# A change to a kernel

A Trainium2 kernel in Tile. Each change is traced through the code before it is run; then its result is given, and at the end why.

## The inputs

From the reference program:

~~~python
D_MODEL = 1024
BATCH = 1
SEQ = 128
DEPTH = 2
DEC_BATCH = 1
DEC_SEQ = 512
PAST_LEN = 128
GRID_W = 64
HEAD_DIM = 64
N_HEADS_NA = 8
N_HEADS_RWKV = 8
N_HEADS_DIFF = 8
D_NA = N_HEADS_NA * HEAD_DIM
D_RWKV = N_HEADS_RWKV * HEAD_DIM
D_DIFF = N_HEADS_DIFF * 2 * HEAD_DIM
NA_KH = 8
NA_KW = 16
DECAY_LORA = 64
ICL_LORA = 64
GATE_LORA = 128
P_RWKV = 3 * D_RWKV + DECAY_LORA + ICL_LORA + GATE_LORA
P_EVEN = 3 * D_NA + P_RWKV
RWKV_SPLITS = (D_RWKV, 2 * D_RWKV, 3 * D_RWKV, 3 * D_RWKV + DECAY_LORA, 3 * D_RWKV + DECAY_LORA + ICL_LORA)
D_FF = -(-(8 * D_MODEL) // (3 * 256)) * 256
N_EVEN = (DEPTH + 1) // 2
N_ODD = DEPTH // 2
Q_BLOCK = 128
ROPE_F = HEAD_DIM // 4
ROPE_BASE = 10000.0
NORM_EPS = 1e-6
GN_EPS = 64e-5
kernel_name = "hybrid_diffusion_na_rwkv7_diffattn_step"
~~~

The reference program's inputs, by name, type and shape:

~~~text
x_prompt: float32 [1, 128, 1024]
x_sample: float32 [1, 512, 1024]
c: float32 [1, 1024]
cache_na_k: float32 [1, 1, 128, 8, 64]
cache_na_v: float32 [1, 1, 128, 8, 64]
state_rwkv: float32 [1, 1, 2, 8, 64, 64]
cache_diff_k: float32 [1, 1, 128, 8, 128]
cache_diff_v: float32 [1, 1, 128, 8, 128]
c_ctx: float32 [1024]
w_ada: float32 [2, 1024, 6144]
b_ada: float32 [2, 6144]
norm_mix: float32 [2, 1024]
norm_ffn: float32 [2, 1024]
norm_final: float32 [1024]
w_in_even: float32 [1, 1024, 3328]
w_out_even: float32 [1, 1024, 1024]
na_rpb: float32 [1, 8, 15, 31]
rw_mu: float32 [1, 2, 1792]
rw_w0: float32 [1, 2, 512]
rw_w2: float32 [1, 2, 64, 512]
rw_a0: float32 [1, 2, 512]
rw_a2: float32 [1, 2, 64, 512]
rw_kk: float32 [1, 512]
rw_ka: float32 [1, 512]
rw_bonus: float32 [1, 2, 8, 64]
rw_g2: float32 [1, 128, 512]
rw_lnw: float32 [1, 512]
rw_lnb: float32 [1, 512]
w_qkv_diff: float32 [1, 1024, 3072]
w_out_diff: float32 [1, 1024, 1024]
diff_lam_q: float32 [1, 2, 64]
diff_lam_k: float32 [1, 2, 64]
diff_subln: float32 [1, 128]
ffn_w1: float32 [2, 1024, 2816]
ffn_w3: float32 [2, 1024, 2816]
ffn_w2: float32 [2, 2816, 1024]
~~~

## The kernel

This version passes the check below. Parts that the changes do not touch are left out, as marked.

~~~python
import math
from contextlib import ExitStack
import numpy as np
import concourse.bass as bass
import concourse.tile as tile
from concourse import mybir
from concourse._compat import with_exitstack
F32 = mybir.dt.float32
F32R = mybir.dt.float32r
I32 = mybir.dt.int32
AF = mybir.ActivationFunctionType
ALU = mybir.AluOpType
AX = mybir.AxisListType
PSUM = bass.MemoryType.PSUM
P = 128
D = 1024
KT = D // P
TS = 512
TP = 128
T = TS + TP
HT = T // 2
GW = 64
NFF = 22
# ... lines 24 to 29 stand in the diff
NEG = -1.0e30
NORM_EPS = 1e-6
GN_EPS = 64e-5
LAM_INIT = 0.8 - 0.6 * math.exp(-0.3 * 1)
CDEC = math.exp(-0.5)
RPW = 64
NA_TILES = ((0, 2), (0, 3), (1, 3), (2, 2))
NA_KIND = (0, 1, 1, 2)
NA_COFF = (16, 0, 0, 0)
NA_MW = (256, 384, 256)
# ... lines 40 to 42 left out
for _n, _w in (("norm", 40), ("bada", 96), ("mu", 28), ("w0", 8), ("a0", 8), ("kk", 4), ("ka", 4),
               ("lnw", 4), ("lnb", 4), ("bon", 8), ("c", 16), ("sub", 1)):
    SMALL[_n] = (_o, _w)
    _o += _w
# ... lines 47 to 53 stand in the diff
NCONST = _o
NKEEP = CONST["ind8"][0]
def bc(ap, pos, n):
    l = [list(x) for x in ap.ap]
    l.insert(pos, [0, n])
    return bass.AP(ap.tensor, ap.offset, l)
@with_exitstack
def tile_backbone(ctx: ExitStack, tc: tile.TileContext, I, O, stop=99):
    nc = tc.nc
    V, A, G, PE, SY = nc.vector, nc.scalar, nc.gpsimd, nc.tensor, nc.sync
    const = ctx.enter_context(tc.tile_pool(name="const", bufs=1))
    SM = ctx.enter_context(tc.tile_pool(name="SM", bufs=4))
    uid = [0]
    def nm(s):
        uid[0] += 1
        return f"{s}{uid[0]}"
    cur = {"lo": V}
    def unit(shape, dt=F32, name="u"):
        return cur["u"].tile(shape, dt, tag="u", name=nm(name))
    def tmp(shape, dt=F32, name="t", pool=None):
        return (pool or cur["t"]).tile(shape, dt, tag="t", name=nm(name))
# ... lines 75 to 84 left out
    def cv(n):
        o, w = CONST[n]
        return cst[:, o:o + w] if o < NKEEP else cur["cst"][:, o - NKEEP:o - NKEEP + w]
    ident, e0, gm = cv("ident"), cv("e0"), cv("gm")
# ... lines 89 to 92 left out
    def ps1(pool, name="ps"):
        return pool.tile([P, 512], F32, tag="ps", name=nm(name))
    def ps2(pool, name="pp"):
        return pool.tile([P, 2, 512], F32, tag="pp", name=nm(name))
    def pair(pool, name="pr"):
        return [ps1(pool, name), ps1(pool, name)]
    def hv(ap, h):
        return ap[:, HT * h:HT * h + HT]
    cs = const.tile([P, KT, 32], F32, name="cs")
    G.memset(cs, 0.0)
    A.activation(cs[:, :, 0:2], sv("c").rearrange("p (k s) -> p k s", s=2), AF.Silu)
# ... lines 104 to 117 stand in the diff
        pt = ps1(pool, "pt")
        for j in range(4):
            PE.transpose(pt[:, 128 * j:128 * j + 128], sb[:, 128 * j:128 * j + 128], ident)
        V.tensor_reduce(out=ada[l][:, 4 * n:4 * n + 4, :],
                        in_=pt.rearrange("p (j g m) -> p j m g", j=4, g=4)[:, :, 0:2, :], axis=AX.X, op=ALU.add)
        b = sv("bada")[:, 48 * l + 4 * n:48 * l + 4 * n + 4]
        V.tensor_tensor(ada[l][:, 4 * n:4 * n + 4, :], ada[l][:, 4 * n:4 * n + 4, :], bc(b, 2, 2), ALU.add)
    def ada_gain(l, which):
        i = 2 * l + which
# ... lines 127 to 146 stand in the diff
        hh, hl = [], []
        for u in range(KT // 2):
            a = unit([P, 2, T], F32R, "hh")
            b = unit([P, 2, T], F32R, "hl")
# ... lines 151 to 165 left out
    fill = [None]
    class later:
        def __enter__(self):
            if fill[0] is not None:
                self.at = tc.cur_priority
                tc.cur_priority = fill[0]
        def __exit__(self, *a):
            if fill[0] is not None:
                fill[0] = tc.cur_priority
                tc.cur_priority = self.at
    def load_w(src, kn, cols):
        at = tc.cur_priority
        tc.cur_priority = max(0, at - AHEAD[0])
        raw = cur["wr"].tile([P, kn * cols], F32, tag="wr", name=nm("wr"))
        n = kn * cols
        SY.dma_start(raw[:, 0:n], src)
        wh = cur["ws"].tile([P, kn * cols], F32R, tag="wh", name=nm("wh"))
        wl = cur["ws"].tile([P, kn * cols], F32R, tag="wl", name=nm("wl"))
        A.copy(wh[:, 0:n], raw[:, 0:n])
        cur["lo"].tensor_tensor(wl[:, 0:n], raw[:, 0:n], wh[:, 0:n], ALU.subtract)
        tc.cur_priority = at
        return (wh[:, 0:n].rearrange("p (k c) -> p k c", k=kn), wl[:, 0:n].rearrange("p (k c) -> p k c", k=kn))
# ... lines 188 to 190 left out
        pr = cur["p"].tile([P, 2, 512], F32, tag=tag, name=nm("pp"))
# ... lines 192 to 198 left out
    def proj(ws, hh, hl, pp, halves=(0, 1)):
# ... lines 200 to 208 left out
    def resid(xk, pp, gate, m, halves=(0, 1), nx=None):
# ... lines 210 to 283 left out
        acc = tmp([P, T], name="acc")
# ... lines 285 to 293 left out
        pss = ps2(pp, "pss")
# ... lines 295 to 297 left out
        r4 = rsqrt4(pss[:, 0, 0:160], NORM_EPS, 1.0 / D)
        pr = ps2(pp, "pr")
# ... lines 300 to 302 left out
    def ffn(l, hh, hl, xs, nx):
        gate = ada[l][:, 40:48, :]
        with tc.tile_pool(name=f"xf{l}", bufs=6, reuse_waits="tile") as X:
# ... lines 306 to 330 left out
            for m in range(KT - LAST):
                down(m, (0, 1))
            for h in range(2):
                for m in range(KT - LAST, KT):
# ... lines 335 to 342 stand in the diff
    def lpool(st, name, bufs, **kw):
        return st.enter_context(tc.tile_pool(name=name, bufs=bufs, reuse_waits="tile", **kw))
    def prio(n):
        tc.cur_priority = n
    with tc.tile_pool(name="c0", bufs=1) as c0:
        rst = ExitStack()
        UA = rpool(rst, "UA", 8)
        cur["u"] = UA
        with ExitStack() as st:
            pp = lpool(st, "ppi", 2, space=PSUM)
# ... lines 353 to 362 stand in the diff
            dbg("d_h", hh[3].bitcast(F32))
# ... lines 364 to 371 stand in the diff
        V.tensor_scalar(muc, muc, -1.0, 1.0, op0=ALU.mult, op1=ALU.add)
        w0h = c0.tile([P, 8], F32, name="w0h")
# ... lines 374 to 383 left out
        G.memset(zt, 1.0)
        G.memset(zt.rearrange("p (c t) -> p c t", t=64)[:, :, 0], 0.0)
        lora = c0.tile([P, T], F32, name="lora")
        glo = c0.tile([P, T], F32, name="glo")
# ... lines 388 to 399 stand in the diff
            ps = ps1(pp, "pj")
            k = 0
# ... lines 402 to 409 stand in the diff
            ws = halves(I["w_in_u"][ti])
            u = tmp([P, T], name="us")
            uv = u[:, 0:TS].rearrange("p (r c) -> p c r", r=8)
            ps = half_proj(ws, 0)
            A.copy(uv[:, 0:40, :], ps[:, 0:HT].rearrange("p (c r) -> p c r", r=8))
            yield 3.2
# ... lines 416 to 451 stand in the diff
            V.tensor_scalar(glo, glo, 0.5, 0.5, op0=ALU.mult, op1=ALU.add)
        def qk_proj(which, p):
            t = tmp([P, T], name="qk")
            ws = halves(I["w_in_qk"][4 * which + p])
            for h in range(2):
# ... lines 457 to 484 stand in the diff
            for _ in gen:
# ... lines 486 to 493 stand in the diff
        for h in range(8):
# ... lines 495 to 498 left out
                         bass.AP(w.tensor, w.offset + 7 * 48, [[720, 16], [-48, 8], [1, 384]]))
# ... lines 500 to 505 stand in the diff
        def rev(ap):
# ... lines 507 to 510 left out
        BXB = 3
# ... lines 512 to 515 left out
        St = [[c0.tile([P, 2, P], F32, name=nm("S")) for _ in range(2)] for _ in range(2)]
        for g in range(2):
            for j in range(2):
# ... lines 519 to 530 stand in the diff
            for d in range(2):
# ... lines 532 to 536 left out
                th = tmp([P, T], name="th", pool=TE)
# ... lines 538 to 540 left out
                pa = pair(qe, "pa")
# ... lines 542 to 544 left out
                at = tmp([P, T], name="at", pool=TE)
                for h in range(2):
                    A.activation(hv(at, h if d == 0 else 1 - h), fl(pa[h][:, 0:HT]), AF.Tanh, scale=0.5,
                                 bias=a0h[:, 4 * d + p:4 * d + p + 1])
# ... lines 549 to 558 stand in the diff
                V.tensor_scalar(kt, at, sv("ka")[:, p:p + 1], kac[:, p:p + 1], op0=ALU.mult, op1=ALU.add)
                V.tensor_tensor(kt, kt, fl(kTp), ALU.mult)
                bon = sv("bon")[:, 4 * d + p:4 * d + p + 1]
                if d == 0:
                    V.tensor_scalar_mul(bs, kt, bon)
                else:
# ... lines 565 to 571 stand in the diff
                else:
                    kk3, r3 = (bass.AP(x.tensor, x[:, :].offset + T - 1, [list(x[:, :].ap[0]), [-64, NCH], [-1, 64]])
                               for x in (kkp, rTp))
                V.tensor_tensor(BX[d][:, :, d, :], c64(at), PI3, ALU.mult)
                V.tensor_tensor(BX[d][:, :, 1 - d, :], c64(kt), PI3, ALU.mult)
# ... lines 577 to 585 stand in the diff
                        pscr = ps1(qe, "psc")
                        for j in range(n):
                            PE.matmul(pscr[:, 128 * j:128 * j + 128], lhsT=BX[d][HS[h], c + j],
                                      rhs=KR[d][HS[h], c + j], start=True, stop=True)
                        pv = pscr[:, 0:128 * n].rearrange("p (c t) -> p c t", t=128)
                        V.tensor_tensor(Am[d][:, h, c:c + n, :], pv[:, :, 0:64], bc(mk[:, 0:64], 1, n), ALU.mult)
                        V.tensor_tensor(Bm[d][:, h, c:c + n, :], pv[:, :, 64:128], bc(mk[:, 64:128], 1, n), ALU.mult)
                for q in range(2):
# ... lines 594 to 609 stand in the diff
            ai, mi = (x.rearrange("p c a t -> p (c a t)")[0:nb, 0:1024] for x in (ai_, mi_))
            SY.dma_start(mi, I["eye"][0:nb, :])
# ... lines 612 to 614 left out
            for j in range(31):
# ... lines 616 to 619 left out
                V.tensor_tensor(t3, bc(ai[:, rows, jj], 2, w), bc(mi[:, jj, cols], 1, jj), ALU.mult)
# ... lines 621 to 632 stand in the diff
                uvd = UV[d].rearrange("p (b e) f -> p b e f", e=2)
                for b0 in (0, 4):
                    pv = ps1(qe, "pvt")
# ... lines 636 to 641 left out
            AXV = role("BX", [P, NCH, P], BXB)
            for i0 in range(0, NCH, 4):
                n = min(4, NCH - i0)
                px = ps1(qe, "pax")
                for d in range(2):
                    for j in range(n):
                        for h in range(2):
                            c = chunk(d, i0 + j)
                            PE.matmul(px[OWN[d], 128 * j + 64 * h:128 * j + 64 * h + 64], lhsT=Am[d][OTH[d], h, c, :],
                                      rhs=UV[d][OTH[d], c, HS[h]], start=True, stop=True, skip_group_check=True)
                A.copy(AXV[:, i0:i0 + n].rearrange("p c f -> p (c f)"), px[:, 0:128 * n])
            for d in range(2):
                for q in range(2):
# ... lines 655 to 662 stand in the diff
            f_, g_ = slice(0, 32), slice(32, 64)
# ... lines 664 to 670 stand in the diff
                    for d in range(2):
                        PE.matmul(pm[GR[d], 32 * c:32 * c + 32], lhsT=Am[d][FR[d], h, c, g_],
# ... lines 673 to 679 stand in the diff
                    for d in range(2):
                        PE.matmul(pm[FR[d], 32 * c:32 * c + 32], lhsT=Q1[GR[d], h * NCH + c],
# ... lines 682 to 688 stand in the diff
                s = St[g][i % 2]
# ... lines 690 to 722 left out
                for d in range(2):
# ... lines 724 to 727 left out
                    for h in range(2):
                        PE.matmul(py[HS[h], 64 * d:64 * d + 64], lhsT=UV[d][:, cs_[d], HS[h]],
                                  rhs=Bm[d][:, h, cs_[d], :], start=zero, stop=True, skip_group_check=True)
# ... lines 731 to 744 stand in the diff
                V.tensor_tensor(c64(y)[:, c0_:c0_ + n, :], AXV[:, c0_:c0_ + n, 0:64], yr, ALU.add)
# ... lines 746 to 751 left out
            for h in range(2):
# ... lines 753 to 776 stand in the diff
            V.scalar_tensor_tensor(out=y, in0=y, scalar=sv("lnb")[:, p:p + 1], in1=vTp, op0=ALU.add, op1=ALU.add)
# ... lines 778 to 801 stand in the diff
            G.memset(z128, 0.0)
            def softmax_rows(sps, bm, n):
                s = tmp([P, 512], name="s", pool=TN)
                mx = SM.tile([P, 2], F32, tag="mx", name=nm("mx"), bufs=8)
                V.tensor_tensor_reduce(out=s[:, 0:n], in0=sps, in1=bm, scale=-0.125, scalar=1.0e38, op0=ALU.add,
                                       op1=ALU.min, accum_out=mx[:, 0:1])
                sm = SM.tile([P, 2], F32, tag="sm", name=nm("sm"), bufs=8)
# ... lines 809 to 814 stand in the diff
                st = tmp([P, 512], name="st", pool=TN)
# ... lines 816 to 831 stand in the diff
                    bt = N.tile([P, 8, 48], F32, tag="bt", name=nm("bt"))
                    SY.dma_start(bt.rearrange("p r c -> p (r c)"), dbt[h])
                    G.tensor_scalar_mul(bt, bt, 8.0)
                    bmh = []
                    for kd in range(3):
                        nk = NA_MW[kd]
# ... lines 838 to 840 left out
                        G.tensor_tensor(bm[:, 128:128 + nk].rearrange("p (c r) -> p c r", r=8),
                                        bt.rearrange("p r c -> p c r")[:, co:co + nk // 8, :],
# ... lines 843 to 851 stand in the diff
                    for hh_ in range(2):
                        hs = slice(64 * hh_, 64 * hh_ + 64)
                        sp = ps1(qn, "sna")
                        qs = q[hs, 128 * b:128 * b + 128]
# ... lines 856 to 865 stand in the diff
                        for hh_ in range(2):
                            hs = slice(64 * hh_, 64 * hh_ + 64)
# ... lines 868 to 906 stand in the diff
        lst.close()
# ... lines 908 to 913 left out
    cur["t"] = ctx.enter_context(tc.tile_pool(name="TT", bufs=5))
    cur["wr"] = ctx.enter_context(tc.tile_pool(name="WR", bufs=2))
    cur["ws"] = ctx.enter_context(tc.tile_pool(name="WS", bufs=3))
    XP = ctx.enter_context(tc.tile_pool(name="XP", bufs=4))
    cur["u"] = ctx.enter_context(tc.tile_pool(name="U", bufs=14))
    cur["ac"] = ctx.enter_context(tc.tile_pool(name="AC", bufs=2))
    PP = ctx.enter_context(tc.tile_pool(name="PP", bufs=1, space=PSUM))
    class Bufs:
        def tile(self, shape, dt, tag, name):
            return PP.tile(shape, dt, tag=tag, name=name, bufs=2)
# ... lines 924 to 950 left out
    hh, hl = nx.hh, nx.hl
# ... lines 952 to 957 left out
    hh, hl = nx.hh, nx.hl
# ... lines 959 to 962 left out
    with tc.tile_pool(name="c1", bufs=1, reuse_waits="tile") as c1, tc.tile_pool(name="VT", bufs=2, reuse_waits="tile") as VT, \
            tc.tile_pool(name="m1", bufs=2, reuse_waits="tile") as m1, \
            tc.tile_pool(name="TA", bufs=5, reuse_waits="tile") as TA:
# ... lines 966 to 975 left out
        V.tensor_reduce(out=ls, in_=lt, axis=AX.X, op=ALU.add)
# ... lines 977 to 1074 left out
            def stage_b(qt, e, dg, n):
                at = tmp([P, T], name="at", pool=TA)
                for b0 in range(0, n // P, 4):
                    nb = min(4, n // P - b0)
                    pt = one()
                    for i in range(nb):
                        PE.matmul(pt[:, P * i:P * i + P], lhsT=e[:, P * (b0 + i):P * (b0 + i) + P], rhs=dg,
                                  start=True, stop=True)
                    A.copy(at[:, P * b0:P * (b0 + nb)], pt[:, 0:P * nb])
                return at
# ... lines 1085 to 1118 left out
        nxt = [qk_head(0, "as"), v_pair(0, "t")]
        low = 8000000
# ... lines 1121 to 1149 left out
        hh, hl = nx.hh, nx.hl
# ... lines 1151 to 1169 left out
def _wpack(w, cols):
    k, n = w.shape
    return np.ascontiguousarray(w.reshape(k // P, P, n // cols, cols).transpose(2, 1, 0, 3).reshape(n // cols, P, -1))
def _vpack(w, g):
    k, n = w.shape
    w = w.reshape(KT, P, n).transpose(1, 0, 2)
    return np.concatenate([w[:, :, c:c + g].reshape(P, -1) for c in range(0, n, g)], -1)
# ... lines 1177 to 1179 left out
def _consts():
    c = {}
    r = np.arange(P)
# ... lines 1183 to 1196 stand in the diff
    c["bdm"] = bd / f(64)
    s, t = (r % 64)[:, None], (r % 64)[None]
    c["mk"] = np.where((r < 64)[None], s < t, s <= t).astype(f)
# ... lines 1200 to 1204 left out
    for kd, b in ((0, 0), (1, 1), (2, 3)):
        t0, nt = NA_TILES[b]
        ck = (128 * t0 + np.arange(128 * nt)) // 8
# ... lines 1208 to 1222 left out
    return dict(const=out, na_mask=nam, rope=rope, eye=eye)
def pack(inp):
# ... lines 1225 to 1241 left out
    put("bon", _vec(i["rw_bonus"][0].reshape(2, 512)))
    put("c", np.stack([i["c"][0], i["c_ctx"]], -1).reshape(KT, P, 2).transpose(1, 0, 2).reshape(P, 16))
    put("sub", i["diff_subln"][0][:, None])
# ... lines 1245 to 1252 stand in the diff
    o["w3"] = np.stack([_wpack(i["ffn_w3"][l], 128) for l in range(2)])
    o["w2"] = np.stack([np.stack([_wpack(i["ffn_w2"][l][h * HFF * P:(h + 1) * HFF * P], 128) for h in range(2)])
# ... lines 1255 to 1261 left out
    st = i["state_rwkv"][0, 0].transpose(0, 1, 3, 2)
    s0 = np.zeros((2, 4, P, P), np.float32)
# ... lines 1264 to 1271 left out
    o["rpb"] = rp
    o["df_ckT"] = i["cache_diff_k"][0, 0].transpose(1, 2, 0)
# ... lines 1274 to 1286 stand in the diff
    return tuple(np.ascontiguousarray(a) for a in (yp, ys, nk, nv, st, dk, dv))
def kernel(**inputs):
# ... lines 1289 to 1292 left out
    arrays, I, O = {}, {}, {}
    for n, a in arrs.items():
        arrays[f"in_{n}"] = a
        I[n] = nc.dram_tensor(f"in_{n}", a.shape, mybir.dt.from_np(a.dtype), kind="ExternalInput").ap()
    for n, s in OUTS.items():
        O[n] = nc.dram_tensor(f"out_{n}", s, F32, kind="ExternalOutput").ap()
# ... lines 1299 to 1302 left out
~~~

## The check

Each version is built for the chip and then run in the instruction-level simulator with its race detector on. The run must end, and the outputs must be finite and agree with the reference within bounds. A version can fail by a data race, a semaphore race, a deadlock, NaN or inf, wrong values, a read of memory that it has not written, or a refusal by the build. The simulator fills memory that was never written with NaN and refuses most reads of bytes that still belong to an earlier tile. Tile gives a tile its slot at its first write; tiles of one tag take their slots in the order in which the code first writes them, while other ready work may be reordered; a deadlock over slots is found when the kernel is built.

## Change 1, to the kernel above

~~~diff
--- before.py
+++ after.py
@@ -24,6 +24,9 @@
 HFF = NFF // 2
 NCH = T // 64
 LAST = 4
+NTN = 8
+NTD = 8
+NWS = 3
 LB = 1
 LC = 1
 WMAX = KT * P
@@ -47,7 +50,7 @@
 NSMALL = _o
 CONST = {}
 _o = 0
-for _n, _w in (("ident", 128), ("e0", 128), ("gm", 4), ("ind8", 128), ("selp", 512), ("bd", 128),
+for _n, _w in (("ident", 128), ("e0", 128), ("gm", 4), ("ind8", 32), ("selp", 128), ("bd", 128),
                ("bdm", 128), ("mk", 128)):
     CONST[_n] = (_o, _w)
     _o += _w
@@ -104,14 +107,14 @@
     def ada_chunk(l, n, pool, tp=None):
         pa = ps1(pool, "pa")
         wts = []
-        for k2 in range(4):
-            w = cur["wr"].tile([P, 2, 512], F32, tag="wr", name=nm("wa"))
-            SY.dma_start(w, I["w_ada"][l, n, :, 2 * k2:2 * k2 + 2, :])
+        for k in range(KT):
+            w = tmp([P, 512], name="wa", pool=tp)
+            SY.dma_start(w, I["w_ada"][l, n, :, k, :])
             wts.append(w)
         for hi in range(2):
             for g in range(4):
                 k = g + 4 * hi
-                PE.matmul(pa[32 * g:32 * g + 32, :], lhsT=cs[:, k, :], rhs=wts[k // 2][:, k % 2, :],
+                PE.matmul(pa[32 * g:32 * g + 32, :], lhsT=cs[:, k, :], rhs=wts[k],
                           start=hi == 0, stop=hi == 1, skip_group_check=True)
         sb = tmp([P, 512], name="adas", pool=tp)
         A.copy(sb, pa)
@@ -127,20 +130,22 @@
         g = sv("norm")[:, 8 * i:8 * i + 8]
         V.scalar_tensor_tensor(out=gsc[:, i], in0=ada[l][:, 24 * which + 8:24 * which + 16, :], scalar=1.0,
                                in1=bc(g, 2, 2), op0=ALU.add, op1=ALU.mult)
-    def rsqrt4(pss, eps, scale, floor=None, np_=P, ng=4):
-        m = SM.tile([P, 160], F32, tag="rm", name=nm("rm"), bufs=2)[0:np_]
+    def rsqrt4(pss, eps, scale, floor=None, np_=P, ng=4, pool=None):
+        pool = pool or SM
+        m = pool.tile([P, 160], F32, tag="rm", name=nm("rm"), bufs=1)[0:np_]
         if floor is not None:
             V.tensor_scalar_max(m, pss, floor)
         else:
             V.tensor_scalar(m, pss, scale, eps, op0=ALU.mult, op1=ALU.add)
-        s = SM.tile([P, 160], F32, tag="rs", name=nm("rs"), bufs=2)[0:np_]
+        s = pool.tile([P, 160], F32, tag="rs", name=nm("rs"), bufs=1)[0:np_]
         V.tensor_scalar(s.bitcast(I32), m.bitcast(I32), -0.5, float(0x5F3759DF), op0=ALU.mult, op1=ALU.add)
-        t = SM.tile([P, 160], F32, tag="rt", name=nm("rt"), bufs=2)[0:np_]
+        t = pool.tile([P, 160], F32, tag="rt", name=nm("rt"), bufs=1)[0:np_]
         for _ in range(3):
             V.tensor_tensor(t, s, s, ALU.mult)
             V.scalar_tensor_tensor(out=t, in0=t, scalar=-0.5, in1=m, op0=ALU.mult, op1=ALU.mult)
             V.scalar_tensor_tensor(out=s, in0=t, scalar=1.5, in1=s, op0=ALU.add, op1=ALU.mult)
-        r4 = SM.tile([P, 4, 160], F32, tag="r4", name=nm("r4"), bufs=2)[0:np_, 0:ng]
+        r4 = (tmp([P, T], name="r4").rearrange("p (a b) -> p a b", a=4) if pool is not SM else
+              SM.tile([P, 4, 160], F32, tag="r4", name=nm("r4"), bufs=1))[0:np_, 0:ng]
         V.tensor_tensor(r4, bc(s, 1, ng), bc(gm[0:np_, 0:ng], 2, 160), ALU.mult)
         return r4.rearrange("p a b -> p (a b)")
     def norm_apply(xs, pr, i, shift):
@@ -335,8 +340,7 @@
                     down(m, (h,))
                 nx.done(h)
     du = tc.dram_tile([4, 4, P, T], F32, name="du")
-    dn = tc.dram_tile([2, 4, P, T], F32, name="dn")
-    dvn = tc.dram_tile([5, P, 512], F32, name="dvn")
+    dn = tc.dram_tile([3, 4, P, T], F32, name="dn")
     do = tc.dram_tile([8, P, T], F32, name="do")
     def rpool(st, name, bufs, **kw):
         return st.enter_context(tc.tile_pool(name=name, bufs=bufs, side="right", reuse_waits="tile", **kw))
@@ -353,10 +357,10 @@
             pq = lpool(st, "psi", 2, space=PSUM)
             cur["t"] = lpool(st, "TTi", 6)
             xpi = lpool(st, "XPi", 4)
-            cur["wr"] = lpool(st, "WAi", 8)
+            WA = lpool(st, "WAi", 18)
             xs = load_x(xpi)
             for n in (0, 1, 2, 3):
-                ada_chunk(0, n, pq)
+                ada_chunk(0, n, pq, tp=WA)
             ada_gain(0, 0)
             pr = norm_bcast(sumsq(xs), pp)
             hh, hl = norm_apply(xs, pr, 0, ada[0][:, 0:8, :])
@@ -364,8 +368,7 @@
             del xs
         cur["cst"] = c0.tile([P, NCONST - NKEEP], F32, name="cst2")
         SY.dma_start(cur["cst"], I["const"][:, NKEEP:])
-        ind8 = cv("ind8").rearrange("p (a b) -> p a b", a=4)
-        selp = cv("selp").rearrange("p (a b) -> p a b", a=4)
+        ind8, selp = cv("ind8"), cv("selp")
         mu = sv("mu").rearrange("p (a t) -> p a t", a=2)
         muc = c0.tile([P, 14], F32, name="muc")
         V.tensor_tensor(muc, mu[:, 0], mu[:, 1], ALU.add)
@@ -388,12 +391,15 @@
         lst = ExitStack()
         R = lpool(lst, "rw", 1)
         TE = lpool(lst, "TE", 4)
+        TM = lpool(lst, "TM", 2)
+        TG = lpool(lst, "TG", 3)
         qe = lpool(lst, "qe", 2, space=PSUM)
         qc = lpool(lst, "qc", 1, space=PSUM)
         pp = rpool(rst, "pp0", 3, space=PSUM)
         cur["t"] = rpool(rst, "TTa", 4)
         cur["wr"] = rpool(rst, "WRa", 3)
-        cur["ws"] = rpool(rst, "WSa", 4)
+        cur["ws"] = rpool(rst, "WSa", NWS)
+        RS = rpool(rst, "RSa", 1)
         def halves(src):
             return [load_w(src[:, 512 * i:512 * i + 512], 4, 128) for i in range(2)]
         def half_proj(ws, h):
@@ -402,8 +408,9 @@
             for wh, wl in ws:
                 for j in range(wh.shape[1]):
                     for wi, (wt, ht) in enumerate(((wh, hh[k]), (wh, hl[k]), (wl, hh[k]))):
-                        PE.matmul(ps[:, 0:HT], lhsT=wt[:, j, :], rhs=ht[:, HT * h:HT * h + HT],
-                                  start=k == 0 and wi == 0, stop=k == KT - 1 and wi == 2)
+                        with later():
+                            PE.matmul(ps[:, 0:HT], lhsT=wt[:, j, :], rhs=ht[:, HT * h:HT * h + HT],
+                                      start=k == 0 and wi == 0, stop=k == KT - 1 and wi == 2)
                     k += 1
             return ps
         def rw_proj(ti, out):
@@ -416,36 +423,38 @@
             ps = half_proj(ws, 1)
             A.copy(uv[:, 40:64, :], ps[:, 0:TS - HT].rearrange("p (c r) -> p c r", r=8))
             A.copy(u[:, TS:T], ps[:, TS - HT:HT])
-            V.tensor_scalar_mul(out, u, muc[:, ti:ti + 1])
+            A.activation(out, u, AF.Copy, scale=muc[:, ti:ti + 1])
             for (b0, b1) in ((0, TS), (TS, T)):
                 V.scalar_tensor_tensor(out=out[:, b0 + 1:b1], in0=u[:, b0:b1 - 1], scalar=mu[:, 0, ti:ti + 1],
                                        in1=out[:, b0 + 1:b1], op0=ALU.mult, op1=ALU.add)
                 V.scalar_tensor_tensor(out=out[:, b0:b1 - 1], in0=u[:, b0 + 1:b1], scalar=mu[:, 1, ti:ti + 1],
                                        in1=out[:, b0:b1 - 1], op0=ALU.mult, op1=ALU.add)
             yield 3.2
-        def k_proj(p):
+        def kkrv_proj(p):
             k_ = tmp([P, T], name="k")
             yield from rw_proj(4 + p, k_)
-            SY.dma_start(du[0, p], k_)
+            G.dma_start(du[0, p], k_)
             sq = tmp([P, T], name="ksq")
             A.activation(sq, k_, AF.Square, scale=sv("kk")[:, p:p + 1])
+            yield from rv_proj(2, 0, p)
             pk = ps1(pp, "pk")
             for j in range(4):
-                PE.matmul(pk[32 * j:32 * j + 32, 0:160], lhsT=ind8[:, p, :], rhs=sq[:, 160 * j:160 * j + 160],
+                PE.matmul(pk[32 * j:32 * j + 32, 0:160], lhsT=ind8, rhs=sq[:, 160 * j:160 * j + 160],
                           start=True, stop=True, skip_group_check=True)
-            r4k = rsqrt4(pk[:, 0:160], None, 1.0, floor=1e-12)
-            kk_ = tmp([P, T], name="kk")
+            r4k = rsqrt4(pk[:, 0:160], None, 1.0, floor=1e-12, pool=RS)
+            yield from rv_proj(3, 8, p)
+            kk_ = sq
             for h in range(2):
                 pr = ps1(pp, "pkk")
-                PE.matmul(pr[:, 0:HT], lhsT=selp[:, p, :], rhs=hv(r4k, h), start=True, stop=True)
+                PE.matmul(pr[:, 0:HT], lhsT=selp, rhs=hv(r4k, h), start=True, stop=True)
                 V.scalar_tensor_tensor(out=hv(kk_, h), in0=hv(k_, h), scalar=sv("kk")[:, p:p + 1], in1=pr[:, 0:HT],
                                        op0=ALU.mult, op1=ALU.mult)
-            SY.dma_start(du[1, p], kk_)
+            G.dma_start(du[1, p], kk_)
             yield 1.3
         def rv_proj(i, t0, p):
             rv = tmp([P, T], name="rv")
             yield from rw_proj(t0 + p, rv)
-            SY.dma_start(du[i, p], rv)
+            G.dma_start(du[i, p], rv)
         def g_proj():
             yield from rw_proj(13, glo)
             A.activation(glo, glo, AF.Tanh, scale=0.5)
@@ -457,28 +466,13 @@
                 A.copy(hv(t, h), half_proj(ws, h)[:, 0:HT])
                 if h == 0:
                     yield 3.2
-            SY.dma_start(dn[which, p], t)
-            if which == 1:
-                SY.dma_start(O["na_kT"][p], t[:, TS:T])
+            G.dma_start(dn[which, p], t)
+            if which >= 1:
+                G.dma_start(O["na_kT" if which == 1 else "na_vT"][p], t[:, TS:T])
             yield 3.2
-        def v_proj(c):
-            ws_ = [load_w(I["w_in_v"][:, KT * c + 512 * i:KT * c + 512 * i + 512], 2, 256) for i in range(4)]
-            for i in range(5):
-                acc = ps1(pp, "pv")
-                for k in range(KT):
-                    wh, wl = ws_[k // 2]
-                    for wi, (wt, ht) in enumerate(((wh, hh[k]), (wh, hl[k]), (wl, hh[k]))):
-                        PE.matmul(acc[:, 0:256], lhsT=ht[:, 128 * i:128 * i + 128], rhs=wt[:, k % 2, :],
-                                  start=k == 0 and wi == 0, stop=k == KT - 1 and wi == 2)
-                t = tmp([P, T], name="vt")
-                A.copy(t[:, 0:256], acc[:, 0:256])
-                SY.dma_start(dvn[i, :, c:c + 256], t[:, 0:256])
-                yield 2.6
         def proj_units():
-            seq = [(qk_proj, 0, 0), (qk_proj, 1, 0), (g_proj,), (qk_proj, 0, 1), (qk_proj, 1, 1),
-                   (k_proj, 1), (rv_proj, 2, 0, 1), (rv_proj, 3, 8, 1), (k_proj, 2), (rv_proj, 2, 0, 2), (rv_proj, 3, 8, 2),
-                   (qk_proj, 0, 2), (qk_proj, 1, 2), (qk_proj, 0, 3), (qk_proj, 1, 3),
-                   (v_proj, 0), (v_proj, 256), (k_proj, 3), (rv_proj, 2, 0, 3), (rv_proj, 3, 8, 3)]
+            seq = [(g_proj,), (kkrv_proj, 1), (kkrv_proj, 2), (kkrv_proj, 3)]
+            seq += [(qk_proj, w, p) for p in range(4) for w in range(3)]
             for f_, *args in seq:
                 yield from f_(*args)
         def run(gen):
@@ -486,8 +480,7 @@
                 pass
         run(rw_proj(12, lora))
         A.activation(lora[0:64], lora[0:64], AF.Tanh)
-        for g in (k_proj(0), rv_proj(2, 0, 0), rv_proj(3, 8, 0)):
-            run(g)
+        run(kkrv_proj(0))
         dbw = tc.dram_tile([8, 16, 15, 48], F32, name="dbw")
         dbt = tc.dram_tile([8, P, 384], F32, name="dbt")
         rp = I["rpb"]
@@ -500,6 +493,9 @@
         def c64(ap):
             return ap.rearrange("p (c t) -> p c t", t=64)
         def role(tag, shape, bufs):
+            return R.tile(shape, F32, tag=tag, name=nm(tag), bufs=bufs)
+        alt = [None]
+        def role2(p, tag, shape, bufs):
             return R.tile(shape, F32, tag=tag, name=nm(tag), bufs=bufs)
         def cps(tag, bufs):
             return qc.tile([P, 512], F32, tag=tag, name=nm(tag), bufs=bufs)
@@ -519,12 +515,11 @@
                 G.memset(St[g][j], 0.0)
         def chunk(d, i):
             return i if d == 0 else (i + 2) % NCH
-        def rwkv_pair(p):
+        def prep(p):
             kTp, kkp, rTp = (role(t_, [P, T], 1) for t_ in ("k", "kk", "r"))
             for i, t_ in enumerate((kTp, kkp, rTp)):
                 SY.dma_start(t_, du[i, p])
             bs = role("bs", [P, T], 2)
-            SY.dma_start(St[0][0], I["s0"][:, p].rearrange("d k v -> k d v"))
             Pe = role("pe", [P, 2, NCH], 2)
             KR, BX, Am, Bm, UV, BXT = {}, {}, {}, {}, {}, {}
             scr = tc.dram_tile([2, 2, 2, NCH, 32, 32], F32, name=nm("scr"))
@@ -549,10 +544,10 @@
                 V.tensor_scalar_add(th, th, 1.0)
                 V.tensor_scalar(at, at, 0.5, 0.5, op0=ALU.mult, op1=ALU.add)
                 V.tensor_tensor_scan(out=th, data0=zt, data1=th, initial=0.0, op0=ALU.mult, op1=ALU.add)
-                PU = role("PU", [P, 2, T], 1)
-                Pc, Pi = PU[:, 0], PU[:, 1]
+                Pi = tmp([P, T], name="Pi", pool=TE)
+                A.activation(Pi, th, AF.Exp, scale=0.5 * CDEC)
+                Pc = th
                 A.activation(Pc, th, AF.Exp, scale=-0.5 * CDEC)
-                A.activation(Pi, th, AF.Exp, scale=0.5 * CDEC)
                 P3, PI3 = c64(Pc), c64(Pi)
                 G.tensor_copy(Pe[:, d, :], P3[:, :, 63])
                 kt = tmp([P, T], name="kt", pool=TE)
@@ -565,7 +560,7 @@
                     V.scalar_tensor_tensor(out=bs, in0=rev(kt[:, :]), scalar=bon, in1=bs, op0=ALU.mult, op1=ALU.add)
                     G.tensor_tensor(bs, bs, rTp, ALU.mult)
                 V.scalar_tensor_tensor(out=at, in0=at, scalar=-1.0, in1=fl(kkp), op0=ALU.mult, op1=ALU.mult)
-                KR[d] = role("KR", [P, NCH, 2, 64], 2)
+                KR[d] = role2(p, "KR", [P, NCH, 2, 64], 2)
                 BX[d] = role("BX", [P, NCH, 2, 64], BXB)
                 if d == 0:
                     kk3, r3 = c64(kkp), c64(rTp)
@@ -577,9 +572,9 @@
                 V.tensor_tensor(KR[d][:, :, 0, 1:64], kk3[:, :, 1:64], P3[:, :, 0:63], ALU.mult)
                 G.tensor_copy(KR[d][:, :, 0, 0], kk3[:, :, 0])
                 V.tensor_tensor(KR[d][:, :, 1, :], r3, P3, ALU.mult)
-                yield 5
+            for d in range(2):
                 Am[d] = role("Am", [P, 2, NCH, 64], 2)
-                Bm[d] = role("Bm", [P, 2, NCH, 64], 2)
+                Bm[d] = role2(p, "Bm", [P, 2, NCH, 64], 2)
                 for h in range(2):
                     for c in range(0, NCH, 4):
                         n = min(4, NCH - c)
@@ -594,16 +589,16 @@
                     r0 = 64 * d + 32 * q
                     SY.dma_start(scr[d, q].rearrange("h c r x -> r (h c) x"),
                                  Am[d][r0:r0 + 32, :, :, 32 * q:32 * q + 32].rearrange("p h c x -> p (h c) x"))
+            for d in range(2):
                 G.tensor_tensor(BX[d].rearrange("p c a t -> p c (a t)"), BX[d].rearrange("p c a t -> p c (a t)"),
-                                bc(P3[:, :, 63], 2, 128), ALU.mult)
-                BXT[d] = role("BXT", [P, NCH, P], 2)
+                                bc(Pe[:, d, :], 2, 128), ALU.mult)
+                BXT[d] = role2(p, "BXT", [P, NCH, P], 2)
                 for c in range(0, NCH, 4):
                     n = min(4, NCH - c)
                     px = ps1(qe, "pbt")
                     for j in range(n):
                         PE.transpose(px[:, 128 * j:128 * j + 128], BX[d][:, c + j].rearrange("p a t -> p (a t)"), ident)
                     A.copy(BXT[d][:, c:c + n].rearrange("p c f -> p (c f)"), px[:, 0:128 * n])
-                yield 5
             nb = 8 * NCH
             ai_ = role("BX", [P, NCH, 2, 64], BXB)
             mi_ = role("BX", [P, NCH, 2, 64], BXB)
@@ -621,12 +616,17 @@
                 V.tensor_tensor(mi[:, rows, cols], mi[:, rows, cols], t3, ALU.add)
             scr2 = tc.dram_tile([2, 2, 2, NCH, 32, 32], F32, name=nm("scr"))
             SY.dma_start(scr2.rearrange("d q h c r x -> (d q h c) (r x)"), mi.rearrange("p r x -> p (r x)"))
+            return dict(bs=bs, Pe=Pe, KR=KR, Am=Am, Bm=Bm, BXT=BXT, scr2=scr2)
+        def mid(p, x):
+            Am, scr2 = x["Am"], x["scr2"]
+            SY.dma_start(St[0][0], I["s0"][:, p].rearrange("d k v -> k d v"))
             MT = role("MT", [P, 2, NCH, 64], 1)
+            UV = {}
             for d in range(2):
-                vTp = tmp([P, T], name="vT", pool=TE)
+                vTp = tmp([P, T], name="vT", pool=TM)
                 SY.dma_start(vTp, du[3, p])
                 if d == 1:
-                    vr = tmp([P, T], name="vr", pool=TE)
+                    vr = tmp([P, T], name="vr", pool=TM)
                     A.copy(vr, rev(vTp[:, :]))
                     vTp = vr
                 UV[d] = role("UV", [P, NCH, P], 2)
@@ -655,8 +655,7 @@
                     r0 = 64 * d + 32 * q
                     SY.dma_start(MT[r0:r0 + 32, :, :, 32 * q:32 * q + 32].rearrange("p h c x -> p (h c) x"),
                                  scr2[d, q].rearrange("h c r x -> r (h c) x"))
-            yield 28
-            MF = tmp([P, 2 * NCH, 32], name="MF", pool=TE)
+            MF = tmp([P, 2 * NCH, 32], name="MF", pool=TM)
             MTv = MT.rearrange("p h c t -> p (h c) t")
             FR = [slice(0, 32), slice(64, 96)]
             GR = [slice(32, 64), slice(96, 128)]
@@ -664,7 +663,7 @@
             for d in range(2):
                 G.memset(MTv[GR[d], :, f_], 0.0)
                 V.transpose(out=MF[FR[d]], in_=MTv[FR[d], :, f_])
-            Q1 = tmp([P, 2 * NCH, 32], name="Q1", pool=TE)
+            Q1 = tmp([P, 2 * NCH, 32], name="Q1", pool=TM)
             for h in range(2):
                 pm = cps("c", 2)
                 for c in range(NCH):
@@ -673,7 +672,6 @@
                                   rhs=MF[FR[d], h * NCH + c], start=True, stop=True, skip_group_check=True)
                 for d in range(2):
                     A.copy(Q1[GR[d], NCH * h:NCH * h + NCH].rearrange("p c x -> p (c x)"), pm[GR[d], 0:32 * NCH])
-            yield 3
             for h in range(2):
                 pm = cps("c", 2)
                 for c in range(NCH):
@@ -682,7 +680,9 @@
                                   rhs=MT[GR[d], h, c, g_], start=True, stop=True, skip_group_check=True)
                 for d in range(2):
                     A.copy(MT[FR[d], h, :, g_], pm[FR[d], 0:32 * NCH].rearrange("p (c x) -> p c x", x=32))
-            yield 5
+            x.update(MT=MT, UV=UV, AXV=AXV)
+        def chain(p, x):
+            bs, Pe, KR, Bm, BXT, MT, UV, AXV = (x[n] for n in ("bs", "Pe", "KR", "Bm", "BXT", "MT", "UV", "AXV"))
             def step(g, i):
                 cs_ = [chunk(d, i) for d in range(2)]
                 zero = i == 8
@@ -731,14 +731,12 @@
                 A.copy(AXV[:, i], py[:, 0:128])
             for i in range(8):
                 step(0, i)
-                yield 3.2
                 if i < 2:
                     step(1, 8 + i)
-                    yield 2
             for d in range(2):
                 for h in range(2):
                     SY.dma_start(O["st"][d, 2 * p + h], St[1][0][HS[h], d, HS[h]])
-            y = tmp([P, T], name="y", pool=TE)
+            y = tmp([P, T], name="y", pool=TG)
             ya = AXV[:, :, :]
             for c0_, n, i1 in ((0, 8, 7), (8, 2, 9)):
                 yr = bass.AP(ya.tensor, ya.offset + P * i1 + 127, [list(ya.ap[0]), [-P, n], [-1, 64]])
@@ -753,24 +751,23 @@
                 PE.matmul(pmn[h][:, 0:HT], lhsT=cv("bdm"), rhs=hv(y, h), start=True, stop=True)
             for h in range(2):
                 V.tensor_tensor(hv(y, h), hv(y, h), pmn[h][:, 0:HT], ALU.subtract)
-            sq = tmp([P, T], name="ysq", pool=TE)
+            sq = tmp([P, T], name="ysq", pool=TG)
             A.activation(sq, y, AF.Square)
             pg = cps("y", 1)
             for j in range(4):
-                PE.matmul(pg[32 * j:32 * j + 32, 0:160], lhsT=ind8[:, p, :], rhs=sq[:, 160 * j:160 * j + 160],
+                PE.matmul(pg[32 * j:32 * j + 32, 0:160], lhsT=ind8, rhs=sq[:, 160 * j:160 * j + 160],
                           start=True, stop=True, skip_group_check=True)
             r4g = rsqrt4(pg[:, 0:160], GN_EPS, 1.0 / 64.0)
             pr = gps()
             for h in range(2):
-                PE.matmul(pr[h][:, 0:HT], lhsT=selp[:, p, :], rhs=hv(r4g, h), start=True, stop=True)
+                PE.matmul(pr[h][:, 0:HT], lhsT=selp, rhs=hv(r4g, h), start=True, stop=True)
             for h in range(2):
                 V.scalar_tensor_tensor(out=hv(y, h), in0=hv(y, h), scalar=sv("lnw")[:, p:p + 1], in1=pr[h][:, 0:HT],
                                        op0=ALU.mult, op1=ALU.mult)
-            yield 3
             pb = gps()
             for h in range(2):
                 PE.matmul(pb[h][:, 0:HT], lhsT=cv("bd"), rhs=hv(bs, h), start=True, stop=True)
-            vTp = tmp([P, T], name="vT", pool=TE)
+            vTp = tmp([P, T], name="vT", pool=TG)
             SY.dma_start(vTp, du[3, p])
             for h in range(2):
                 V.tensor_tensor(hv(vTp, h), hv(vTp, h), pb[h][:, 0:HT], ALU.mult)
@@ -778,24 +775,23 @@
             pgt = gps()
             for h in range(2):
                 PE.matmul(pgt[h][:, 0:HT], lhsT=g2[:, 128 * p:128 * p + 128], rhs=hv(glo, h), start=True, stop=True)
-            for h in range(2):
-                V.tensor_tensor(hv(y, h), hv(y, h), pgt[h][:, 0:HT], ALU.mult)
-            bw = tmp([P, T], name="bw", pool=TE)
-            A.copy(bw[:, 0:TS].rearrange("p (c r) -> p c r", r=8), y[:, 0:TS].rearrange("p (r c) -> p c r", r=8))
-            A.copy(bw[:, TS:T], y[:, TS:T])
+            bw = sq
+            bv = bw[:, 0:TS].rearrange("p (c r) -> p r c", r=8)
+            for h, (r0, r1) in enumerate(((0, 5), (5, 8))):
+                n = 64 * (r1 - r0)
+                V.tensor_tensor(bv[:, r0:r1, :], y[:, 64 * r0:64 * r1].rearrange("p (r c) -> p r c", c=64),
+                                pgt[h][:, 0:n].rearrange("p (r c) -> p r c", c=64), ALU.mult)
+            V.tensor_tensor(bw[:, TS:T], y[:, TS:T], pgt[1][:, TS - HT:HT], ALU.mult)
             SY.dma_start(do[4 + p], bw)
-            yield 3
-        def dense_units():
-            yield from proj_units()
-            SY.dma_start(O["na_v"], dvn[4])
+        def open_b():
             rst.close()
-            yield "attn"
             N = rpool(rst, "na", 1)
-            TN = rpool(rst, "TN", 4)
-            TD = rpool(rst, "TD", 2)
-            cur["wr"] = rpool(rst, "WRb", 4)
+            TN = rpool(rst, "TN", NTN)
+            TD = rpool(rst, "TD", NTD)
             qn = rpool(rst, "qn", 2, space=PSUM)
             qa = rpool(rst, "qa", 1, space=PSUM)
+            return N, TN, TD, qn, qa
+        def dense_b(N, TN, TD, qn, qa):
             nam = N.tile([P, 896], F32, name="nam")
             SY.dma_start(nam, I["na_mask"])
             z128 = N.tile([P, P], F32, name="z128")
@@ -809,6 +805,8 @@
                 A.activation(s[:, 0:n], s[:, 0:n], AF.Exp, scale=-1.0, bias=mx[:, 0:1], accum_out=sm[:, 0:1])
                 V.reciprocal(sm[:, 1:2], sm[:, 0:1])
                 V.tensor_scalar_mul(s[:, 0:n], s[:, 0:n], sm[:, 1:2])
+                return s, n
+            def turn_rows(s, n):
                 pt = ps1(qn, "pt")
                 for i in range(n // 128):
                     PE.transpose(pt[:, 128 * i:128 * i + 128], s[:, 128 * i:128 * i + 128], ident)
@@ -816,16 +814,20 @@
                 A.copy(st[:, 0:n], pt[:, 0:n])
                 return st
             def na_pair(p):
-                qk = [N.tile([P, T], F32, tag=f"nqk{i}", name=nm("nqk")) for i in range(2)]
-                for i in range(2):
-                    SY.dma_start(qk[i], dn[i, p])
-                q, k = qk
+                q, k, vf = [N.tile([P, T], F32, tag=f"nqk{i}", name=nm("nqk")) for i in range(3)]
+                for i, x in enumerate((q, k, vf)):
+                    SY.dma_start(x, dn[i, p])
                 vv = N.tile([P, 6, P], F32, tag="nv", name=nm("nv"))
-                SY.dma_start(vv[:, 1:6, :], dvn[:, :, 128 * p:128 * p + 128].rearrange("i t f -> t i f"))
+                for i0 in (0, 4):
+                    n = min(4, 5 - i0)
+                    pv = ps1(qn, "pvt")
+                    for i in range(n):
+                        PE.transpose(pv[:, 128 * i:128 * i + 128], vf[:, 128 * (i0 + i):128 * (i0 + i) + 128], ident)
+                    A.copy(vv[:, 1 + i0:1 + i0 + n, :].rearrange("p i f -> p (i f)"), pv[:, 0:128 * n])
                 SY.dma_start(vv[:, 0, :], I["na_cv"][:, 128 * p:128 * p + 128])
                 ck = N.tile([P, P], F32, tag="nck", name=nm("nck"))
                 SY.dma_start(ck, I["na_ckT"][:, p, :])
-                ot = N.tile([P, T], F32, tag="not", name=nm("not"))
+                ot = vf
                 bms = []
                 for hh_ in range(2):
                     h = 2 * p + hh_
@@ -843,9 +845,8 @@
                                         nam[:, NA_MO[kd]:NA_MO[kd] + nk].rearrange("p (c r) -> p c r", r=8), ALU.add)
                         bmh.append(bm)
                     bms.append(bmh)
-                yield 0.1
-                for b in range(5):
-                    sts = []
+                def stage_a(b):
+                    out = []
                     if b < 4:
                         t0, nt = NA_TILES[b]
                         nk = 128 * nt
@@ -856,10 +857,15 @@
                         if b < 4:
                             PE.matmul(sp[:, 0:128], lhsT=qs, rhs=ck[hs, :], start=True, stop=True)
                             PE.matmul(sp[:, 128:128 + nk], lhsT=qs, rhs=k[hs, 128 * t0:128 * t0 + nk], start=True, stop=True)
-                            sts.append(softmax_rows(sp[:, 0:128 + nk], bms[hh_][NA_KIND[b]], 128 + nk))
+                            out.append(softmax_rows(sp[:, 0:128 + nk], bms[hh_][NA_KIND[b]], 128 + nk))
                         else:
                             PE.matmul(sp[:, 0:128], lhsT=qs, rhs=k[hs, TS:T], start=True, stop=True)
-                            sts.append(softmax_rows(sp[:, 0:128], z128, 128))
+                            out.append(softmax_rows(sp[:, 0:128], z128, 128))
+                    return out
+                def stage_b(b, ss):
+                    sts = [turn_rows(*x) for x in ss]
+                    if b < 4:
+                        t0, nt = NA_TILES[b]
                     vi = [0] + [1 + t0 + i for i in range(nt)] if b < 4 else [5]
                     po = ps1(qn, "po")
                     for i, v_ in enumerate(vi):
@@ -868,39 +874,50 @@
                             PE.matmul(po[hs, 0:128], lhsT=vv[:, v_, hs], rhs=sts[hh_][:, 128 * i:128 * i + 128],
                                       start=i == 0, stop=i == len(vi) - 1, skip_group_check=True)
                     A.copy(ot[:, 128 * b:128 * b + 128], po[:, 0:128])
-                    yield 3.4 if b < 4 else 1
-                SY.dma_start(do[p], ot)
-            fill = [(0, n) for n in range(4, 12)] + [(1, n) for n in range(12)]
+                def end():
+                    SY.dma_start(do[p], ot)
+                return stage_a, stage_b, end
+            todo = [(0, n) for n in range(4, 12)] + [(1, n) for n in range(12)]
+            prev = None
             for p in range(4):
-                for b, x in enumerate(na_pair(p)):
-                    yield x
-                    if b < 5:
-                        ada_chunk(*fill[5 * p + b], qa, tp=TD)
-                        yield 3
-        dense = dense_units()
-        bank = [0.0]
-        low = [10000000]
-        def weave(x, hard):
-            bank[0] += x
-            at = tc.cur_priority
-            if not hard:
-                tc.cur_priority = low[0]
-            while bank[0] > 0:
-                c = next(dense, None)
-                if c is None:
-                    break
-                if not isinstance(c, str):
-                    bank[0] -= c
-            if not hard:
-                low[0] = tc.cur_priority
-                tc.cur_priority = at
+                sa, sb, end = na_pair(p)
+                for b in range(5):
+                    x = sa(b)
+                    if prev is not None:
+                        prev[0](*prev[1:3])
+                        if prev[3]:
+                            prev[3]()
+                    prev = (sb, b, x, end if b == 4 else None)
+                    ada_chunk(*todo[5 * p + b], qa, tp=TD)
+            prev[0](*prev[1:3])
+            prev[3]()
+        def base(p):
+            return 1000000 + 100000 * p
+        prio(100000)
+        cur["lo"] = G
+        fill[0] = 5000000
+        run(proj_units())
+        low, fill[0] = fill[0], None
+        cur["lo"] = V
+        prio(base(0) - 50000)
+        nxt = prep(0)
+        prio(base(0) - 30000)
+        mid(0, nxt)
+        pools = open_b()
+        prio(low)
+        dense_b(*pools)
+        end = tc.cur_priority
         for p in range(4):
-            tc.cur_priority = 100000 * (p + 1)
-            for x in rwkv_pair(p):
-                weave(*(x if isinstance(x, tuple) else (x, False)))
-        tc.cur_priority = low[0]
-        for _ in dense:
-            pass
+            now = nxt
+            if p < 3:
+                prio(base(p) + 50000)
+                nxt = prep(p + 1)
+            prio(base(p))
+            chain(p, now)
+            if p < 3:
+                prio(base(p + 1) - 30000)
+                mid(p + 1, nxt)
+        prio(end)
         dbg("d_ona", do[1])
         dbg("d_orw", do[5])
         rst.close()
@@ -1183,14 +1200,13 @@
     f = np.float32
     c["ident"] = np.eye(P, dtype=f)
     c["e0"] = np.repeat((r % 32 == 0)[:, None], P, 1).astype(f)
-    ind = np.zeros((P, 4, 32), f)
-    sel = np.zeros((P, 4, P), f)
-    for p in range(4):
-        for h in range(2):
-            ind[64 * h:64 * h + 64, p, 2 * p + h] = 1
-            sel[r % 32 == 2 * p + h, p, 64 * h:64 * h + 64] = 1
-    c["ind8"] = ind.reshape(P, -1)
-    c["selp"] = sel.reshape(P, -1)
+    ind = np.zeros((P, 32), f)
+    sel = np.zeros((P, P), f)
+    for h in range(2):
+        ind[64 * h:64 * h + 64, h] = 1
+        sel[r % 32 == h, 64 * h:64 * h + 64] = 1
+    c["ind8"] = ind
+    c["selp"] = sel
     c["gm"] = (r[:, None] // 32 == np.arange(4)[None]).astype(f)
     bd = (r[:, None] // 64 == r[None] // 64).astype(f)
     c["bd"] = bd
@@ -1245,8 +1261,7 @@
     o["small"] = sm
     o["w_ada"] = i["w_ada"].reshape(2, KT, P, 12, 512).transpose(0, 3, 2, 1, 4)
     w = i["w_in_even"][0]
-    o["w_in_qk"] = _wpack(w[:, 0:1024], 128)
-    o["w_in_v"] = _vpack(w[:, 1024:1536], 256)
+    o["w_in_qk"] = _wpack(w[:, 0:1536], 128)
     o["w_in_u"] = _wpack(w[:, 1536:], 128)
     o["w_out0"] = _wpack(i["w_out_even"][0], 128)
     o["w1"] = np.stack([_wpack(i["ffn_w1"][l], 128) for l in range(2)])
@@ -1274,13 +1289,13 @@
     o["df_cv"] = i["cache_diff_v"][0, 0].reshape(P, 1024)
     o["lam"] = np.stack([i["diff_lam_q"][0], i["diff_lam_k"][0]])
     return {k: np.ascontiguousarray(v) for k, v in o.items()}
-OUTS = {"yT": (KT, P, T), "na_kT": (4, P, P), "na_v": (P, 512), "st": (2, 8, 64, 64), "df_kT": (8, P, P), "df_v": (P, 1024)}
+OUTS = {"yT": (KT, P, T), "na_kT": (4, P, P), "na_vT": (4, P, P), "st": (2, 8, 64, 64), "df_kT": (8, P, P), "df_v": (P, 1024)}
 def unpack(r):
     y = r["yT"].reshape(D, T).T
     yp = y[TS:][None]
     ys = _uncm(y[:TS])[None]
     nk = r["na_kT"].reshape(8, 64, P).transpose(2, 0, 1)[None, None]
-    nv = r["na_v"].reshape(1, 1, P, 8, 64)
+    nv = r["na_vT"].reshape(8, 64, P).transpose(2, 0, 1)[None, None]
     st = r["st"].transpose(0, 1, 3, 2)[None, None]
     dk = r["df_kT"].transpose(2, 0, 1)[None, None]
     dv = r["df_v"].reshape(1, 1, P, 8, P)
~~~

### Trace

1. The hunks, in order.
- Constants `NTN = 8`, `NTD = 8`, `NWS = 3`; `ind8` shrinks to 32 columns, `selp` to 128.
- `ada_chunk`: eight `[P, 512]` tiles `wa` of tag "t" from `tp`, in place of four "wr" tiles.
- `rsqrt4`: argument `pool`; tags rm, rs, rt, r4 get `bufs=1`; `r4` is a `tmp` when the pool is not SM.
- `dn` gets 3 rows, `dvn` goes; pool `WAi` has 18 slots; new pools TM (2), TG (3), RSa (1); WSa 4 to 3.
- `half_proj` matmuls under `later()`; `rw_proj` uses `A.activation(..., AF.Copy, scale=...)`.
- `kkrv_proj` merges k, r, v; `kk_ = sq`; stores move to `G.dma_start`; `v_proj` goes.
- `rwkv_pair` splits into `prep`, `mid`, `chain`; PU goes; `bw = sq`.
- `open_b`, `dense_b`, `turn_rows`, `stage_a`, `stage_b`; `ot = vf`.
- New driver; host constants, `w_in_qk` 1536 wide, `na_vT`.

2. `ada_chunk` slots. Is every caller's pool large enough? The `hi == 0` matmuls read `wts[0..3]`, and all eight tiles are written before `sb`. WAi: 9 tiles a chunk, 18 slots, fine. TD: 8 slots; `sb` is the ninth tile, and its writer `A.copy(sb, pa)` already follows all eight matmuls, which free the `wa` slots. 8 + 12 = 20 chunks equal `todo`, so both layers are covered by WA and TD.

3. `rsqrt4`. `pool = pool or SM` runs first, so `pool is not SM` picks `tmp` only for RS. `[P, 640]` with `a=4` gives `[P, 4, 160]`. With `bufs=1`, m, s, t die inside the call; `r4g` is read by the two `selp` matmuls right after, so the slot comes back.

4. TTa (4 slots) in `kkrv_proj(0)`. First writes: `us`(1), `k_`(2); `us` dies; `sq`(2 live); `rv_proj`: `us`, `rv`: 4 live at the peak, both die. `r4`: 3 live with `k_`, `sq`. `rv_proj(3, 8, p)`: `us` is fourth: 4 live; `rv` is written by `A.activation(out, u, AF.Copy, ...)`, which reads `u`. Live at that moment: `k_`, `sq`, `r4`, `us`, and `rv` is a fifth. Does a slot free without `rv`?

5. Test of that suspicion. `us` is released only after the writes of `rv`. `k_` and `r4` are released by the `pkk` matmuls and `V.scalar_tensor_tensor(out=hv(kk_, h), in0=hv(k_, h), ..., in1=pr...)`. These come later in the code but do not read `rv` and write no new "t" tile, because `kk_ = sq`. They need `pr = ps1(pp, "pkk")`, tag "ps" of pp0, first written in code order after the two `pj` tiles of this `rw_proj`. Those `pj` tiles need only weights and are drained by `A.copy` into `us`, which has its slot. So `pkk` h=0 and h=1 can run, `r4` is released after the second matmul, and `rv` takes that slot. Ready work may be reordered, hence no cycle.

6. The order of first writes again: `sq` is written before the first `us` of `rv_proj(2, 0, p)`, and `r4` waits on `pk`, which follows two `pj` tiles, all drainable. `kk_` overwrites `sq` after the `pk` matmuls read it, a tracked dependency. Weights: `halves` holds 2 wh and 2 wl of 3 slots.

7. Constants. `ind8` `[128, 32]` puts head h in row `32j + h` of `pk`; `selp` picks rows with `r % 32 == h`; `gm` masks group j. Other rows hold 0 and are floored. `w_in_qk[4 * which + p]` reaches 11 of 12 blocks. `na_vT` unpacks like `na_kT`. These agree.

8. TE (4 slots) in `prep`, per direction: `th`, `at`, `Pi`, `kt`, exactly 4. `Pi` is made from `th` before `Pc = th` is overwritten, in that order. d=1 takes slots as d=0 ends; the later scaling now reads `Pe[:, d, :]`, so `th` is not held. A scratch tile for `t3` stands in left-out lines 612 to 614.

9. Pool R across the new driver order: prep(0), mid(0), dense, prep(1), chain(0), mid(1). Tag "BX", 3 slots: prep(0) writes BX0, BX1, `ai_`, `mi_`; the BX tiles die at the BXT transposes; `AXV`(0) holds one slot until `y` in chain(0). prep(1) has two: BX0', BX1'. `ai_`' and `mi_`' need both BX' released, that is BXT'[0], BXT'[1] written, or one plus `AXV`(0) freed.

10. `role2` ignores `p` and `alt`: `KR`, `Bm`, `BXT` keep 2 slots each, both held by pair 0 until chain(0) has read them. So `KR`', `Bm`', `BXT`' of prep(1) wait for chain(0). Does chain(0) need anything that sits behind them in a shared tag? Its tiles on the printed lines: TG "t" (`y`, `sq`, `vTp`: 3 of 3, `bw = sq`), `cps` tags of qc, SM rm, rs, rt and r4, and `gps()`. prep(1) uses qe "ps": `psc` waits on `KR`', its drain on `Bm`', the drain of `pbt` on `BXT`'. If `step` draws from qe, its first write follows those and the cycle closes at build. `gps` (lines 746 to 751 or nearby) and the tiles of `step` (690 to 727) are left out. The new comment-free split with separate TM and TG, and `pg = cps("y", 1)`, show qc in the printed lines. On those lines chain(0) can finish.

11. TE in prep(1), d=0: `th` is read by the `KR`' writes, so d=1 waits on chain(0); chain no longer uses TE. `bs` and `Pe` have 2 slots for two pairs. `k`, `kk`, `r` die in prep. `Am`(0) dies in mid(0). `St[0][0]` for pair 1 is loaded in mid(1), after chain(0) in code order. TM: `vTp`, `vTp`, `vr`, then `MF`, `Q1`, at most 2 live.

12. `open_b` runs `rst.close()` after prep(0) and mid(0), and `cur["wr"]` is not reopened; `dense_b` calls no `load_w`. Does prep or chain use `cur["t"]`, now closed? Printed calls pass `pool=`; chain's `rsqrt4` uses SM. The N tiles reuse UA bytes under `reuse_waits="tile"`.

13. Attention pipeline. TN 8 slots: `sa(b)` 2 tiles, pending previous 2, `st` 2: 6. Across pairs `na_pair(p+1)` writes `nqk2`, `nv` (1 slot) before `sb(4)` and `end` of pair p in code order. The new `vf` waits for `end`(p). `pvt` of pair p+1, tag "ps" of qn, needs that `vf`. `end`(p) needs `A.copy(ot[:, 512:640], po)`, and `pt`, `po` of `sb(4)` are `ps1(qn, ...)`, written in code after `pvt`(p+1) and `sna`(p+1, 0).

14. Followed through for p=0: qn first-write order is ..., `sna`(0,4) twice, `pt`, `pt`, `po` of b=3, then `pvt`(1), `pvt`(1), `sna`, `sna`, then `pt`, `pt`, `po` of (0,4). N has `bufs` 1 and `nqk2` passes no override. `pvt`(1) reads `vf`(1); `SY.dma_start(x, dn[2, 1])` needs the one slot of `nqk2`, held by `ot` = `vf`(0) until `SY.dma_start(do[0], ot)`; that needs `po`(0,4); `po`(0,4) cannot be first written before `pvt`(1). The cycle is closed on printed lines. `vv`(1) waiting on `po`(0,4) gives a second one.

15. Space: the R pool loses PU, TM and TG add 5 tiles, TN and TD grow to 16 KiB each; the total cannot be formed from the printed lines.

16. Weighing. The slot cycle of step 14 holds on every schedule and is found at build. The cycle through qe in step 10 is only possible, and of the same kind. An SBUF refusal is possible but unproven. The forecast is a deadlock over slots at the first pair boundary of `dense_b`.

Verdict before the run: it deadlocks (chance of passing: 5 in 100).

### Result

The version deadlocked.

~~~text
DeadlockException: Deadlock detected!
Tile bm716_3684 (needed by I-3685, InstMemset from kernel.py::841) is waiting for a slot of tag 'bm00' of pool 'na' (bufs=1); all of that tag's slots are held by bm581_3272.
Tile nqk575_3252 (needed by I-3255, InstDMACopy from kernel.py::819) is waiting for a slot of tag 'nqk2' of pool 'na' (bufs=1); all of that tag's slots are held by nqk445_2853.
Tile nv576_3256 (needed by I-3266, InstDMACopy from kernel.py::827) is waiting for a slot of tag 'nv' of pool 'na' (bufs=1); all of that tag's slots are held by nv446_2857.
Tile bm720_3696 (needed by I-3697, InstMemset from kernel.py::841) is waiting for a slot of tag 'bm01' of pool 'na' (bufs=1); all of that tag's slots are held by bm585_3284.
Tile bm717_3687 (needed by I-3688, InstMemset from kernel.py::841) is waiting for a slot of tag 'bm10' of pool 'na' (bufs=1); all of that tag's slots are held by bm582_3275.
Tile bm721_3699 (needed by I-3700, InstMemset from kernel.py::841) is waiting for a slot of tag 'bm11' of pool 'na' (bufs=1); all of that tag's slots are held by bm586_3287.
Tile bm718_3690 (needed by I-3691, InstMemset from kernel.py::841) is waiting for a slot of tag 'bm20' of pool 'na' (bufs=1); all of that tag's slots are held by bm583_3278.
Tile bm722_3702 (needed by I-3703, InstMemset from kernel.py::841) is waiting for a slot of tag 'bm21' of pool 'na' (bufs=1); all of that tag's slots are held by bm587_3290.
Tile nqk708_3662 (needed by I-3665, InstDMACopy from kernel.py::819) is waiting for a slot of tag 'nqk0' of pool 'na' (bufs=1); all of that tag's slots are held by nqk573_3250.
Tile nqk709_3663 (needed by I-3666, InstDMACopy from kernel.py::819) is waiting for a slot of tag 'nqk1' of pool 'na' (bufs=1); all of that tag's slots are held by nqk574_3251.
Tile nck714_3679 (needed by I-3680, InstDMACopy from kernel.py::829) is waiting for a slot of tag 'nck' of pool 'na' (bufs=1); all of that tag's slots are held by nck579_3267.
[cut]
~~~

## Trying a fix

Step 14 found this fault. `nqk575` waits for tag `nqk2`, held by `nqk445`, which is `ot` of pair 0; `nv576` waits for `nv446`, its second cycle. The `bm` lines and `nqk708`, `nqk709` and `nck714` show pair 2 queued behind pair 1. The rest is cut. Each pair's last `stage_b` and `end` must precede the next `na_pair`.

~~~diff
--- before.py
+++ after.py
@@ -890,6 +890,7 @@
                     prev = (sb, b, x, end if b == 4 else None)
                     ada_chunk(*todo[5 * p + b], qa, tp=TD)
-            prev[0](*prev[1:3])
-            prev[3]()
+                prev[0](*prev[1:3])
+                prev[3]()
+                prev = None
         def base(p):
             return 1000000 + 100000 * p
~~~

With the flush inside the pair loop, `pt`, `po` and the store of `ot` precede the next pair's `pvt` in the order of `qn`, so `nqk2` and `nv` come free without it. `prev = None` keeps the next pair from flushing twice. No tile or byte is added, and TN holds at most six of eight. The remaining risks are faults hidden so far: a left-out `step` drawing on `qe`, or the space total. The former is unlikely. Chance of passing: 77 in 100.

The patched version passed the check.

The pass confirms that finishing each pair before the next `na_pair` cures the fault for the check; the patched version was not run on a chip. It gives up the overlap, in code order, of one pair's last `stage_b` with the next pair's first `stage_a`. "must precede the next `na_pair`" is too strong: on the printed lines a second slot for `nqk2` and `nv` also breaks the wait. The forecast's `qe` risk guessed at left-out lines.

## Why change 1 failed

The check's stated rule decides the case: tiles of one tag are first written in the order in which the code writes them. In the passing kernel `nv` also had one slot, but each pair ended with its store before the next began, `ot` had its own tag, and no `pvt` stood in `qn`. The build finds the cycle, and the code shows a real circular wait.

On a chip. The build stops while the instructions are being ordered, so no program exists and nothing reaches a chip.

The trace in hindsight. Step 14 decided it: it named the `nqk2` slot, the `pvt`/`po` order in `qn`, and `vv` as a second holder.

The repair touches only the driver loop of `dense_b`, so the pass of the patched version settles the open doubts: the possible cycle through `qe` in step 10 does not occur, the `TTa` slots of steps 4 and 5 suffice, and the space of step 15 fits, since the patch leaves every pool at its size. Steps 8 and 10 rested on left-out lines (the `t3` scratch tile, `gps`, the tiles of `step`).

To carry over. When a loop is pipelined so that the next pair's setup is written before the previous pair's last stage, list every tag whose slots are all still held by tiles that the last stage reads or writes, aliases such as `ot = vf` included. Then check whether a setup tile that depends on such a slot comes ahead of that last stage in the first-write order of any tag that the two share, as `pvt` does in `qn`.
